# A change to a kernel

A Trainium2 kernel in Tile. Each change is traced through the code before it is run; then its result is given, and at the end why.

## The inputs

From the reference program:

~~~python
D_MODEL = 2048
BATCH = 1
SEQ = 128
DEPTH = 1
DEC_BATCH = 1
DEC_SEQ = 512
PAST_LEN = 128
GRID_W = 64
MIX_W = D_MODEL
GROUP_W = MIX_W // 4
POOL_WINDOWS = (2, 4, 8, 16)
POOL_CH = GROUP_W // len(POOL_WINDOWS)
LRU_W = GROUP_W
LRU_BLOCKS = 8
LRU_BLOCK_W = LRU_W // LRU_BLOCKS
LRU_CONV = 4
LRU_C = 8.0
CM_W = GROUP_W
CM_CONV = 31
NA_HEADS = 8
NA_HEAD_DIM = GROUP_W // NA_HEADS
NA_KH = 8
NA_KW = 16
Q_BLOCK = 128
D_FF = ((8 * D_MODEL // 3 + 255) // 256) * 256
N_MOD = 6
P_POOL = 0
P_LRU_X = P_POOL + GROUP_W
P_LRU_G = P_LRU_X + LRU_W
P_CM = P_LRU_G + LRU_W
P_QKV = P_CM + 2 * CM_W
D_IN = P_QKV + 3 * GROUP_W
EPS = 1e-6
NEG_INF = -1e30
kernel_name = 'hybrid_pool_lru_conv_natten_prefix_step'
~~~

The reference program's inputs, by name, type and shape:

~~~text
x_prompt: float32 [1, 128, 2048]
x_sample: float32 [1, 512, 2048]
cache_k: float32 [1, 1, 128, 8, 64]
cache_v: float32 [1, 1, 128, 8, 64]
state_lru: float32 [1, 1, 2, 512]
c: float32 [1, 2048]
c_ctx: float32 [2048]
w_ada: float32 [1, 2048, 12288]
b_ada: float32 [1, 12288]
g_pre_mix: float32 [1, 2048]
g_post_mix: float32 [1, 2048]
g_pre_ffn: float32 [1, 2048]
g_post_ffn: float32 [1, 2048]
w_in: float32 [1, 2048, 4096]
pool_w: float32 [1, 4, 128, 128]
pool_scale: float32 [1, 512]
lru_conv_w: float32 [1, 4, 512]
lru_conv_b: float32 [1, 512]
lru_gate_w: float32 [1, 2, 2, 8, 64, 64]
lru_gate_b: float32 [1, 2, 2, 512]
lru_lambda: float32 [1, 2, 512]
cm_dw_w: float32 [1, 31, 512]
cm_dw_b: float32 [1, 512]
cm_ln_g: float32 [1, 512]
cm_ln_b: float32 [1, 512]
cm_pw_w: float32 [1, 512, 512]
cm_pw_b: float32 [1, 512]
na_rpb: float32 [1, 8, 15, 31]
w_out: float32 [1, 2048, 2048]
ffn_w1: float32 [1, 2048, 5632]
ffn_w3: float32 [1, 2048, 5632]
ffn_w2: float32 [1, 5632, 2048]
~~~

## The kernel

This version passes the check below. Parts that the changes do not touch are left out, as marked.

~~~python
from contextlib import ExitStack
import concourse.bass as bass
import concourse.tile as tile
from concourse import mybir
from concourse._compat import with_exitstack
F32 = mybir.dt.float32
F32R = mybir.dt.float32r
AF = mybir.ActivationFunctionType
ALU = mybir.AluOpType
AX = mybir.AxisListType
P = 128
D = 2048
TP = 128
TS = 512
T = TP + TS
NT = T // P
KD = D // P
KH = 4
NFF = 44
CF = 4
NC = NFF // CF
XA = 384
EPS = 1e-6
GW = 64
WINDOWS = (2, 4, 8, 16)
SEQS = ((0, TP), (TP, TS))
V_GPM, V_GPF, V_PS, V_LCW, V_LCB, V_LGB, V_LAM, V_H0 = 0, 16, 32, 36, 52, 56, 72, 80
V_DWW, V_DWB, V_LNG, V_LNB, V_PWB, V_BADA = 88, 212, 216, 220, 224, 228
NV = 228 + 96
def f32(ap):
    return ap.bitcast(F32)
class Stream:
    def __init__(self, nc, pools, part_pools):
        self.nc, self.pools, self.part_pools = nc, pools, part_pools
        self.items, self.pieces = [], []
        self.loaded = self.cut = self.at = 0
        self.ahead = 0
        self.out = {k: 0 for k in pools}
        self.part_out = [0] * len(part_pools)
        self.raw, self.parts = {}, {}
    def add(self, src, dims, split, where="raw"):
        j = len(self.items)
        self.items.append((src, dims, split, where))
        self.pieces += [(j, 0), (j, 1)] if split else [(j, None)]
    @staticmethod
    def size(dims):
        n = 1
        for x in dims:
            n *= x
        return n
    def view(self, t, dims):
        v = t[:, 0:self.size(dims)]
        if len(dims) == 2:
            v = v.rearrange("p (a b) -> p a b", a=dims[0])
        if len(dims) == 3:
            v = v.rearrange("p (a b c) -> p a b c", a=dims[0], b=dims[1])
        return v
    def load(self):
        while self.loaded < len(self.items):
            src, dims, split, where = self.items[self.loaded]
            pool, most = self.pools[where]
            if self.out[where] >= most:
                return
            t = pool().tile([P, 1024], F32, tag="raw", name=f"raw{self.loaded}")
            self.nc.sync.dma_start(out=self.view(t, dims), in_=src)
            self.raw[self.loaded] = t
            self.out[where] += 1
            self.loaded += 1
    def cut_ahead(self, upto):
        while self.cut <= upto and self.cut < len(self.pieces):
# ... lines 71 to 74 left out
            if split:
# ... lines 76 to 82 left out
                hi = pool.tile([P, 512], F32R, tag="hi", name=f"hi{self.cut}")
                lo = pool.tile([P, 512], F32R, tag="lo", name=f"lo{self.cut}")
                self.nc.scalar.copy(hi[:, 0:n], t)
                self.nc.vector.tensor_tensor(out=lo[:, 0:n], in0=t, in1=f32(hi[:, 0:n]), op=ALU.subtract)
                self.parts[self.cut] = (hi, lo, i)
                self.part_out[i] += 1
                if half:
                    self.raw.pop(j)
                    self.out[where] -= 1
            self.cut += 1
    def take(self, hold=0):
        i = self.at
        for j in [j for j in self.parts if j < i - hold]:
            self.part_out[self.parts.pop(j)[2]] -= 1
        for j in [j for j in self.raw if not self.items[j][2] and j < self.pieces[i][0]]:
            self.raw.pop(j)
            self.out[self.items[j][3]] -= 1
        self.load()
        self.cut_ahead(i)
        self.load()
        self.cut_ahead(i + self.ahead)
        self.load()
        self.at += 1
        j, half = self.pieces[i]
        src, dims, split, where = self.items[j]
        if split:
            hi, lo, _ = self.parts[i]
            d = (dims[0] // 2,) + tuple(dims[1:])
            return self.view(hi, d), self.view(lo, d)
        return self.view(self.raw[j], dims)
@with_exitstack
def backbone(ctx: ExitStack, tc: tile.TileContext, a, outs):
    nc = tc.nc
    y_all, o_k, o_v, o_st = outs
    pool = lambda name, bufs=1, **kw: ctx.enter_context(tc.tile_pool(name=name, bufs=bufs, **kw))
# ... lines 118 to 122 left out
    resid = rctx.enter_context(tc.tile_pool(name="resid", bufs=1, side="right"))
    ps = pool("ps", 8, space=bass.MemoryType.PSUM)
    dram = pool("dram", 1, space=bass.MemoryType.DRAM)
    def bank(name):
        return ps.tile([P, 512], F32, tag="b", name=name)
    def mm(out, lhsT, rhs, start, stop):
        nc.tensor.matmul(out=out, lhsT=lhsT, rhs=rhs, start=start, stop=stop)
    vec = const.tile([P, NV], F32, name="vec")
    cst = const.tile([P, P + 96], F32, name="cst")
    ident = cst[:, 0:P]
    ones = const.tile([P, 1], F32, name="ones")
    eps = const.tile([P, 1], F32, name="eps")
    cs = const.tile([P, KD, 32], F32, name="cs")
    S1 = const.tile([P, KD, 2], F32, name="S1")
    H1 = const.tile([P, KD, 2], F32, name="H1")
    S2 = const.tile([P, KD, 2], F32, name="S2")
    H2 = const.tile([P, KD, 2], F32, name="H2")
    gm1 = const.tile([P, 512], F32, name="gm1")
    gm2 = const.tile([P, 512], F32, name="gm2")
    lc = const.tile([P, 2, 8], F32, name="lc")
    sm = const.tile([P, 8, 8], F32, name="sm")
    ssq = const.tile([P, NT, 8], F32, name="ssq")
    smallp = pool("smallp")
    mask = cst[:, P:P + 96].rearrange("p (t j) -> p t j", t=3)
    RhG = [resid.tile([P, 4, T], F32R, name=f"RhG{k}") for k in range(KD // 4)]
    RlG = [resid.tile([P, 4, T], F32R, name=f"RlG{k}") for k in range(KD // 4)]
    Rh = [RhG[k // 4][:, k % 4, :] for k in range(KD)]
    Rl = [RlG[k // 4][:, k % 4, :] for k in range(KD)]
    HALF = (slice(0, XA), slice(XA, T))
    pools = {}
    def scope(name, bufs=1, **kw):
        c = ExitStack()
        return c.enter_context(tc.tile_pool(name=name, bufs=bufs, **kw)), c
    def small(name):
        return smallp.tile([P, 1], F32, tag="r", name=name, bufs=12)
    def rsqrt_steps(r, v, t):
        nc.scalar.activation(out=r, in_=v, func=AF.Sqrt)
        nc.vector.reciprocal(out=r, in_=r)
        yield
        nc.vector.tensor_tensor(out=t, in0=v, in1=r, op=ALU.mult)
        nc.vector.tensor_tensor(out=t, in0=t, in1=r, op=ALU.mult)
        yield
        nc.vector.tensor_scalar(out=t, in0=t, scalar1=-0.5, scalar2=1.5, op0=ALU.mult, op1=ALU.add)
        nc.vector.tensor_tensor(out=r, in0=r, in1=t, op=ALU.mult)
    def rsqrt(r, v, t):
        for _ in rsqrt_steps(r, v, t):
            pass
    def token_sum(b, src, first, last):
        for t in range(NT):
            mm(b[:, t:t + 1], src[:, t * P:(t + 1) * P], ones, first, last)
    def spread(v, name):
        bs = [bank(name + "a"), bank(name + "b")]
        for t in range(NT):
            b, c = (bs[0], t) if t < 3 else (bs[1], t - 3)
            mm(b[:, c * P:(c + 1) * P], v[:, t:t + 1].to_broadcast([P, P]), ident, True, True)
        return bs
    ud = dram.tile([32, P, T], F32, name="ud")
    x2d = dram.tile([NT, P, D], F32, name="x2d")
    more = {"n": 0}
    class Count:
        def __init__(self, key):
            self.key = key
        def __gt__(self, n):
            return more[self.key] > n
# ... lines 187 to 189 left out
    ada6 = w_ada.rearrange("(k p) (m c) -> k p m c", p=P, m=6)
    def ada_item(m0, sub, k):
        return (ada6[k, :, m0:m0 + 2, sub * 512:(sub + 1) * 512], (2, 512), False, "ada" if m0 == 0 else "raw")
    def gate_item(m, half, k):
        return (ada6[k, :, m, half * 1024:(half + 1) * 1024], (1024,), False)
    order = []
    for i in range(4):
        order += [("ca", i, 12 + i), ("cg", i, 16 + i)]
    for i in range(4):
        order += [("lx", i, 4 + i), ("lg", i, 8 + i)]
    for i in range(4):
        order += [("q", i, 20 + i), ("k", i, 24 + i), ("v", i, 28 + i)]
    for i in range(4):
        order += [("pl", i, i)]
    KC0 = 4
    TAPS = 3
    N_KEPT = 8
    first_order = [order[n][2] for n in range(31, -1, -1)]
    def step(items, emit):
        for it in items:
            st.add(*it)
        return emit
    def add(pairs):
        return [step(items, emit) for items, emit in pairs]
    def merge(main, side, upto=None):
        upto = upto or len(main)
        out, j = [], 0
        for i, m in enumerate(main):
            out.append(m)
            e = min(len(side), (len(side) * (i + 1) + upto - 1) // upto)
            out += side[j:e]
            j = e
        return out + side[j:]
    fillers = []
    def advance(n=1):
        for _ in range(n):
            for f in list(fillers):
                try:
                    next(f)
                except StopIteration:
                    fillers.remove(f)
    def drain():
        while fillers:
            advance()
    acc_bank = {}
    def ada_steps(m0, sub, dS, dH, vg, then=None):
        def one(k):
            def emit():
                g = st.take()
                if k == 0:
                    acc_bank[m0, sub] = bank(f"ada{m0}_{sub}")
                b = acc_bank[m0, sub]
                for j in range(4):
                    mm(b[32 * j:32 * j + 32, 0:256], cs[:, k, :],
                       g[:, j // 2, 256 * (j % 2):256 * (j % 2) + 256], k == 0, k == KD - 1)
                if k == KD - 1:
                    fillers.append(ada_end(m0, sub, dS, dH, vg, then))
            return [ada_item(m0, sub, k)], emit
        return [one(k) for k in range(KD)]
    def ada_end(m0, sub, dS, dH, vg, then):
        b = acc_bank.pop((m0, sub))
        t = rowp.tile([P, 512], F32, tag="row", name=f"am{m0}_{sub}")
        (nc.vector.tensor_copy if m0 == 0 else nc.scalar.copy)(t[:, 0:256], b[:, 0:256])
        yield
        pt = bank(f"at{m0}_{sub}")
# ... lines 255 to 258 left out
        for m, q0, dst in ((m0, 0, dH), (m0 + 1, 2, dS)):
            bias = vec[:, V_BADA + 16 * m + 4 * sub:V_BADA + 16 * m + 4 * sub + 4].rearrange(
                "p (j b o) -> p j b o", b=2, o=1)
            nc.vector.tensor_tensor(
                out=dst[:, ks, :].rearrange("p (j b) c -> p j b c", b=2),
                in0=pv[:, q0:q0 + 2, :, 0:2], in1=bias.to_broadcast([P, 2, 2, 2]), op=ALU.add)
        nc.vector.tensor_scalar(out=dS[:, ks, :], in0=dS[:, ks, :], scalar1=1.0, scalar2=None, op0=ALU.add)
        nc.vector.tensor_tensor(
            out=dS[:, ks, :], in0=dS[:, ks, :],
            in1=vec[:, vg + 4 * sub:vg + 4 * sub + 4].rearrange("p (k o) -> p k o", o=1).to_broadcast([P, 4, 2]),
            op=ALU.mult)
        if then is not None:
            for k in range(4 * sub, 4 * sub + 4):
                then(k)
                yield
    def gate_steps(m, dst, row):
        def one(k, half):
            def emit():
                if k == 0 and half == 0:
                    acc_bank[m] = bank(f"gate{m}")
                if k == KD - 4 and half == 0:
                    rws = [rowp.tile([P, 512], F32, tag="row", name=f"row{m}_{i}") for i in range(2)]
                    for i in range(2):
                        nc.gpsimd.dma_start(out=rws[i], in_=a["rows"][row, i])
                    acc_bank[m, "rows"] = rws
                b = acc_bank[m]
                g = st.take()
                for j in range(2):
                    q = 2 * half + j
                    mm(b[32 * q:32 * q + 32, :], cs[:, k, :], g[:, 512 * j:512 * j + 512],
                       k == 0, k == KD - 1)
                if k == KD - 1 and half == 1:
                    b = acc_bank.pop(m)
                    rws = acc_bank.pop((m, "rows"))
                    nc.vector.tensor_tensor(out=dst, in0=b, in1=rws[0], op=ALU.add)
                    nc.vector.tensor_tensor(out=dst, in0=dst, in1=rws[1], op=ALU.mult)
            return [gate_item(m, half, k)], emit
        return [one(k, half) for k in range(KD) for half in range(2)]
# ... lines 297 to 299 left out
    def gemm_b(b0, b1, hi, lo, ks, first, last):
        for kk, k in enumerate(ks):
            s0, s1 = first and kk == 0, last and kk == len(ks) - 1
            for w, r, x, y in ((hi, Rh, s0, False), (hi, Rl, False, False), (lo, Rh, False, s1)):
                if b0 is not None:
                    mm(b0[:, 0:XA], w[:, kk, :], r[k][:, 0:XA], x, y)
                if b1 is not None:
                    mm(b1[:, 0:T - XA], w[:, kk, :], r[k][:, XA:T], x, y)
    def sb(name):
        return pools["s"].tile([P, T], F32, tag="s", name=name)
    def part_load(n):
        if n >= N_KEPT and n < 32:
            f = order[n][2]
            t = sb(f"u{f}")
            nc.sync.dma_start(out=t, in_=ud[f])
            parts[f] = t
    def first_step(i):
        fs = first_order[2 * i:2 * i + 2]
        def emit(e):
            hi, lo = st.take()
            f = fs[e]
            b0, b1 = bank(f"w{f}a"), bank(f"w{f}b")
            gemm_b(b0, b1, hi[:, 0], lo[:, 0], range(KC0), True, True)
            t = sb(f"u{f}")
            nc.scalar.copy(t[:, 0:XA], b0[:, 0:XA])
            nc.scalar.copy(t[:, XA:T], b1[:, 0:T - XA])
            if 2 * i + e < 32 - N_KEPT:
                nc.gpsimd.dma_start(out=ud[f], in_=t)
            else:
                parts[f] = t
            advance()
        src = a["w_in"][i * 2:i * 2 + 2, :, 0:KC0, :].rearrange("f p k c -> p f k c")
        def both():
            emit(0)
            emit(1)
        return [(src, (2, KC0, P), True)], both
    def last_step(n):
        kind, i, f = order[n]
        def emit(g):
            if g == 0:
                part_load(n + 1)
                acc_bank["w"] = (bank(f"w{f}a"), bank(f"w{f}b"))
            b0, b1 = acc_bank["w"]
            k0 = KC0 + 6 * g
            hi, lo = st.take()
            gemm_b(b0, b1, hi, lo, range(k0, k0 + 3), g == 0, False)
            advance()
            hi, lo = st.take()
            gemm_b(b0, b1, hi, lo, range(k0 + 3, k0 + 6), False, g == 1)
            if g == 1:
                t = parts.pop(f)
                if kind == "q":
                    o = sb(f"q{i}")
                    nc.vector.tensor_tensor(out=o[:, 0:P], in0=b0[:, 0:P], in1=t[:, 0:P], op=ALU.add)
                    ov = o[:, P:T].rearrange("p (t r c) -> p r t c", t=4, r=8)
                    tv = t[:, P:T].rearrange("p (r t c) -> p r t c", t=4, r=8)
                    nc.vector.tensor_tensor(
                        out=ov[:, 0:4], in0=b0[:, P:XA].rearrange("p (r t c) -> p r t c", t=4, r=4),
                        in1=tv[:, 0:4], op=ALU.add)
                    nc.vector.tensor_tensor(
                        out=ov[:, 4:8], in0=b1[:, 0:T - XA].rearrange("p (r t c) -> p r t c", t=4, r=4),
                        in1=tv[:, 4:8], op=ALU.add)
                    t = o
                else:
                    nc.vector.tensor_tensor(out=t[:, 0:XA], in0=b0[:, 0:XA], in1=t[:, 0:XA], op=ALU.add)
                    nc.vector.tensor_tensor(out=t[:, XA:T], in0=b1[:, 0:T - XA], in1=t[:, XA:T], op=ALU.add)
                    if kind == "cg":
                        nc.scalar.activation(out=t, in_=t, func=AF.Sigmoid)
                u[kind, i] = t
                ready[kind, i] = True
        it = lambda g: [(a["w_in"][31 - n, :, KC0 + 6 * g:KC0 + 6 * g + 6, :], (6, P), True)]
        return [(it(0), lambda: emit(0)), (it(1), lambda: emit(1))]
    def put_y(k, b0, b1, func, bias, scale):
        tmp = sb(f"y{k}")
        for b, s in ((b0, HALF[0]), (b1, HALF[1])):
            n = s.stop - s.start
            kw = {} if bias is None else {"bias": bias}
            nc.scalar.activation(out=Rh[k][:, s], in_=b[:, 0:n], func=func, scale=scale, **kw)
            nc.scalar.activation(out=tmp[:, s], in_=b[:, 0:n], func=func, scale=scale, **kw)
        nc.vector.tensor_tensor(out=Rl[k], in0=tmp, in1=f32(Rh[k]), op=ALU.subtract)
    def put_f32(k, t):
        nc.scalar.copy(Rh[k], t)
        nc.vector.tensor_tensor(out=Rl[k], in0=t, in1=f32(Rh[k]), op=ALU.subtract)
    Y_CM, Y_POOL, Y_ATT, Y_LRU = 0, 4, 8, 12
    row_of = {Y_POOL: 0, Y_LRU: 4, Y_CM: 8, Y_ATT: 12}
    y_att, y_lru = {}, {}
    def attention():
        raws, combs, vtoks, kvps = {}, {}, {}, {}
        def load_raw(hp):
            r_ = sb(f"rpb{hp}")[:, 0:512].rearrange("p (e x) -> p e x", e=2)
            nc.gpsimd.dma_start(out=r_, in_=a["rpb"][:, 2 * hp:2 * hp + 2, :])
            raws[hp] = r_
        def pre(hp):
            r_ = raws.pop(hp)
            comb = pools["x"].tile([P, 3, 512], F32, tag="comb", name=f"comb{hp}")
# ... lines 395 to 413 left out
            vtok = pools["x"].tile([P, 8, P], F32, tag="vtok", name=f"vtok{hp}", bufs=2)
            kvp = pools["x"].tile([P, 2, P], F32, tag="kvp", name=f"kvp{hp}", bufs=2)
# ... lines 416 to 431 left out
        def cols(t):
            return (0, 24) if t == 0 else (16 * t - 8, 24 if t == 3 else 32)
        def score(hp, t):
# ... lines 435 to 447 left out
            prs = [pools["x"].tile([P, 384], F32, tag="pr", name=f"pr{hp}_{t}_{e}", bufs=2) for e in range(2)]
            s4s = [pools["x"].tile([P, 4], F32, tag="s4", name=f"s4{hp}_{t}_{e}", bufs=6) for e in range(2)]
# ... lines 450 to 481 left out
        def turn(hp, t, prs):
            res = []
            for e in range(2):
                pr = prs[e]
                pb = bank(f"pt{hp}_{t}_{e}")
                pt = pools["x"].tile([P, 384], F32, tag="ptt", name=f"ptt{hp}_{t}_{e}", bufs=2)
# ... lines 488 to 550 left out
    def conv():
        for i in range(4):
# ... lines 553 to 559 left out
            side = pools["x"].tile([P, T], F32, tag="side", name=f"side{i}", bufs=2)
# ... lines 561 to 564 left out
            for n, d in enumerate([d for d in range(-15, 16) if d]):
                for s0, m in SEQS:
# ... lines 567 to 571 left out
                    else:
                        t = pools["x"].tile([P, TS], F32, tag="tap", name=f"tap{i}_{n}_{s0}", bufs=4)
# ... lines 574 to 580 left out
    def conformer_end():
        pw = pools["x"].tile([P, 4, 512], F32, tag="pw", name="pw")
# ... lines 583 to 607 left out
        v, rs, t = sb("cv"), sb("crs"), sb("crt")
# ... lines 609 to 617 left out
        for _ in range(2):
# ... lines 619 to 650 left out
        def mix_(g):
            o = outs_.pop(g)
            bs = [bank(f"pl{g}a"), bank(f"pl{g}b")]
            for h, s in enumerate(HALF):
                mm(bs[h][:, 0:s.stop - s.start], pwt[:, g, :], o[:, s], True, True)
            put_y(Y_POOL + g, bs[0], bs[1], AF.Copy, None, vec[:, V_PS + g:V_PS + g + 1])
# ... lines 657 to 666 left out
    def lru():
        x_ = pools["x"]
        xb, hf, gws, ri, ms_ = {}, {}, {}, {}, {}
        def load_gw(d):
            for g in range(2):
                gw = sb(f"gw{d}{g}")[:, 0:512].rearrange("p (i c) -> p i c", i=4)
                nc.gpsimd.dma_start(out=gw, in_=a["gate_w"][:, 8 * d + 4 * g:8 * d + 4 * g + 4, :])
                gws[d, g] = gw
        def gates(d, i):
            for g in range(2):
                idx = (d * 2 + g) * 4 + i
                bs = [bank(f"lg{idx}a"), bank(f"lg{idx}b")]
                for h, s in enumerate(HALF):
                    mm(bs[h][:, 0:s.stop - s.start], gws[d, g][:, i, :], xb[i][:, s], True, True)
                o = x_.tile([P, T], F32, tag="l", name=f"lr{idx}", bufs=8)
                for h, s in enumerate(HALF):
                    nc.scalar.activation(out=o[:, s], in_=bs[h][:, 0:s.stop - s.start], func=AF.Sigmoid,
                                         bias=vec[:, V_LGB + idx:V_LGB + idx + 1])
                ri[i, g] = o
        def decays(d, i):
            c = d * 4 + i
            m_ = sb(f"lm{c}")
            nc.scalar.activation(out=m_, in_=ri[i, 0], func=AF.Tanh, scale=lc[:, 1, c:c + 1])
            nc.scalar.activation(out=ri[i, 0], in_=ri[i, 0], func=AF.Exp, scale=lc[:, 0, c:c + 1])
            nc.gpsimd.tensor_tensor(out=ri[i, 1], in0=ri[i, 1], in1=xb[i], op=ALU.mult)
            if d == 1:
                xb.pop(i)
            ms_[i] = m_
        def scan(d, i):
# ... lines 696 to 699 left out
            for s0, n in SEQS:
                s = slice(s0, s0 + n) if d == 0 else (
                    slice(s0 + n - 1, s0 - 1 if s0 else None, -1))
                init = vec[:, V_H0 + d * 4 + i:V_H0 + d * 4 + i + 1] if s0 else 0.0
                nc.vector.tensor_tensor_scan(out=h[:, s], data0=a_[:, s], data1=m_[:, s], initial=init,
                                             op0=ALU.mult, op1=ALU.add)
            e = TP - 1 if d == 0 else 0
            nc.gpsimd.dma_start(out=o_st[d, i * P:(i + 1) * P].rearrange("(p o) -> p o", o=1), in_=h[:, e:e + 1])
            if d == 0:
                hf[i] = h
            else:
                nc.gpsimd.tensor_tensor(out=hf[i], in0=hf[i], in1=h, op=ALU.add)
                nc.gpsimd.tensor_tensor(out=hf[i], in0=hf[i], in1=u.pop(("lg", i)), op=ALU.mult)
                y_lru[i] = hf.pop(i)
        load_gw(0)
        for i in range(4):
            while not ready.get(("lx", i)):
                yield
            x = u.pop(("lx", i))
            o = sb(f"xb{i}")
            w = vec[:, V_LCW + 4 * i:V_LCW + 4 * i + 4]
# ... lines 721 to 728 left out
            xb[i] = o
            x = None
            yield
            if i:
# ... lines 733 to 736 left out
        for d in range(2):
# ... lines 738 to 742 left out
            for i in range(4):
                nc.scalar.activation(out=ms_[i], in_=ms_[i], func=AF.Sqrt)
            yield
            if d == 0:
                while not ready.get(("lg", 3)):
                    yield
                for i in range(4):
                    nc.scalar.activation(out=u["lg", i], in_=u["lg", i], func=AF.Gelu_apprx_tanh)
                for i in range(4):
                    scan(0, i)
# ... lines 753 to 762 left out
    def mixers():
        pools["x"], c = scope("mixp")
        yield from conv()
        yield from conformer_end()
        c.close()
        pools["x"], c = scope("lrup")
        yield from lru()
        c.close()
        pools["x"], c = scope("attp")
        yield from attention()
        c.close()
# ... lines 774 to 777 left out
    nc.vector.memset(ones, 1.0)
    nc.vector.memset(eps, EPS)
    pools["s"], s_ctx = scope("sp", 24)
    pools["ada"], ada_ctx = scope("adap", 5)
# ... lines 782 to 784 left out
    nc.scalar.activation(out=cs.rearrange("p k (r c) -> p k r c", c=2), in_=ctv.to_broadcast([P, KD, 16, 2]),
                         func=AF.Silu)
    xt = []
    for k in range(KD):
        t = sb(f"xT{k}")
        nc.sync.dma_start(out=t, in_=a["xT"][k])
        xt.append(t)
    def h_low(k):
        nc.vector.tensor_tensor(out=Rl[k], in0=xt[k], in1=f32(Rh[k]), op=ALU.subtract)
        xt[k] = None
    def h_make(k):
        t = xt[k]
        for cond, s in ((0, slice(0, TP)), (1, slice(TP, T))):
            nc.vector.tensor_scalar(out=t[:, s], in0=t[:, s], scalar1=S1[:, k, cond:cond + 1],
                                    scalar2=H1[:, k, cond:cond + 1], op0=ALU.mult, op1=ALU.add)
        nc.scalar.copy(Rh[k], t)
        if k % 4:
            h_low(k - 1)
        if k % 4 == 3:
            h_low(k)
    def norms():
        for k in range(4, KD):
            nc.vector.tensor_tensor(out=xt[k], in0=xt[k], in1=rs1, op=ALU.mult)
            if k % 2:
                yield
    p_ada0 = add(ada_steps(0, 0, S1, H1, V_GPM, h_make))
    ada1 = [x for sub in (1, 2, 3) for x in ada_steps(0, sub, S1, H1, V_GPM, h_make)]
    p_c0 = add(merge([first_step(i) for i in range(16)], ada1, 14))
    rest = gate_steps(2, gm1, 0)
    for sub in range(4):
        rest += ada_steps(3, sub, S2, H2, V_GPF)
    p_c1 = add(merge([x for n in range(32) for x in last_step(n)], rest))
    is_main = [not any(e is y for _, y in rest) for e in p_c1]
    kgroups = []
    for y0 in (Y_CM, Y_LRU, Y_ATT, Y_POOL):
        for h in range(2):
            kgroups.append((y0 + 2 * h, row_of[y0] // 2 + h))
    wbank, mix, gbank = {}, {}, {}
    def wout_step(n, gi, ts):
        y0, kg = kgroups[gi]
        def emit():
            if gi == 0:
                for t in ts:
                    wbank[t] = bank(f"wo{n}_{t}")
            for kk in range(2):
                hi, lo = st.take()
                k = y0 + kk
                s0, s1 = gi == 0 and kk == 0, gi == 7 and kk == 1
                for t in ts:
                    tt = slice(t * P, (t + 1) * P)
                    mm(wbank[t], Rh[k][:, tt], hi[:, 0, :], s0, False)
                    mm(wbank[t], Rh[k][:, tt], lo[:, 0, :], False, False)
                    mm(wbank[t], Rl[k][:, tt], hi[:, 0, :], False, s1)
                    if s1:
                        b = wbank.pop(t)
                        cc = slice(n * 512, n * 512 + 512)
                        if t not in mix:
                            mix[t] = pools["x"].tile([P, D], F32, tag="mix", name=f"mix{t}", bufs=5)
                        nc.vector.tensor_copy(mix[t][:, cc], b)
                        jk = pools["x"].tile([P, 512], F32, tag="jk", name=f"jk{n}_{t}")
                        nc.scalar.activation(out=jk, in_=b, func=AF.Square, accum_out=ssq[:, t, n:n + 1])
                advance(2 if ts == (3, 4) else 1)
        src = w_out[kg * 256:(kg + 1) * 256, n * 512:(n + 1) * 512].rearrange("(k p) c -> p k c", p=P)
        return [(src, (2, 512), True)], emit
    gate2 = gate_steps(5, gm2, 1)
    p_wo = [add([wout_step(0, gi, range(NT)) for gi in range(8)])]
    p_wo.append(add(merge([wout_step(1, gi, range(NT)) for gi in range(8)], gate2[0:8])))
    p_wo.append(add(merge([wout_step(2, gi, range(NT)) for gi in range(8)], gate2[8:16])))
    p_wo.append(add(merge([wout_step(3, gi, (0, 1, 2)) for gi in range(8)], gate2[16:20])))
    p_wo.append(add(merge([wout_step(3, gi, (3, 4)) for gi in range(8)], gate2[20:32])))
    gh, gl, acc, hb, late = {}, {}, {}, {}, []
    def ff1_step(f, which, kh, part="XY"):
        wsrc = w1 if which == 0 else w3
        def emit():
            key = f, which
            if kh == 0:
                b = hb.get(key, [None, None])
                for i, p_ in enumerate("XY"):
                    if p_ in part:
                        b[i] = bank(f"h{which}_{f}{p_}")
                hb[key] = b
            b0, b1 = hb[key]
            for h in range(2):
                hi, lo = st.take()
                k0 = kh * 8 + h * 4
                gemm_b(b0 if "X" in part else None, b1 if "Y" in part else None, hi, lo,
                       range(k0, k0 + 4), k0 == 0, k0 == 12)
                advance(1)
            if kh == 1 and "Y" in part:
                hb.pop(key)
                fp = pools["x"]
                if which == 0:
                    s = fp.tile([P, T], F32, tag="si", name=f"si{f}", bufs=2)
                    nc.scalar.activation(out=s[:, 0:XA], in_=b0[:, 0:XA], func=AF.Silu)
                    nc.scalar.activation(out=s[:, XA:T], in_=b1[:, 0:T - XA], func=AF.Silu)
                    hb["s"] = s
                else:
                    s = hb["s"]
                    nc.vector.tensor_tensor(out=s[:, 0:XA], in0=b0[:, 0:XA], in1=s[:, 0:XA], op=ALU.mult)
                    nc.vector.tensor_tensor(out=s[:, XA:T], in0=b1[:, 0:T - XA], in1=s[:, XA:T], op=ALU.mult)
                    gh[f] = fp.tile([P, T], F32R, tag="gh", name=f"gh{f}", bufs=6)
                    gl[f] = fp.tile([P, T], F32R, tag="gl", name=f"gl{f}", bufs=6)
                    nc.scalar.copy(gh[f], s)
                    nc.vector.tensor_tensor(out=gl[f], in0=s, in1=f32(gh[f]), op=ALU.subtract)
        return [(wsrc[f, :, kh * 8:kh * 8 + 8, :], (8, P), True)], emit
    def ff2_step(c, n, kg):
        r0 = (c * CF + 2 * kg) * P
        cc = slice(n * 512, n * 512 + 512)
        last = c == NC - 1
        by_tile = last and n >= 2
        def evac(t, n):
            b = wbank.pop(t)
            cc = slice(n * 512, n * 512 + 512)
            if c == 0:
                if t not in acc:
                    acc[t] = pools["x"].tile([P, D], F32, tag="acc", name=f"acc{t}", bufs=5)
                nc.scalar.copy(acc[t][:, cc], b)
            else:
                nc.vector.tensor_tensor(out=acc[t][:, cc], in0=b, in1=acc[t][:, cc], op=ALU.add)
            if last:
                jk = pools["x"].tile([P, 512], F32, tag="jk", name=f"jf{n}_{t}")
                nc.scalar.activation(out=jk, in_=acc[t][:, cc], func=AF.Square, accum_out=ssq[:, t, n:n + 1])
                nc.vector.tensor_tensor(out=acc[t][:, cc], in0=acc[t][:, cc], in1=G2[:, 0 if t == 0 else 1, cc],
                                        op=ALU.mult)
                if n == 3:
                    final(t)
        def part(t, kk, hi, lo):
            tt = slice(t * P, (t + 1) * P)
            f = c * CF + kk
            mm(wbank[t], gh[f][:, tt], hi[:, 0, :], kk == 0, False)
            mm(wbank[t], gh[f][:, tt], lo[:, 0, :], False, False)
            mm(wbank[t], gl[f][:, tt], hi[:, 0, :], False, kk == 3)
        def emit():
            for h in range(2):
                kk = 2 * kg + h
                if by_tile:
                    late.append(st.take(hold=len(late)))
                    continue
                hi, lo = st.take()
                for t in range(NT):
                    if kk == 0:
                        wbank[t] = bank(f"f2_{c}_{n}_{t}")
                    part(t, kk, hi, lo)
                    if kk == 3:
                        evac(t, n)
                advance(1)
            if len(late) == 8:
                for t in range(NT):
                    for i in range(8):
                        if i % 4 == 0:
                            wbank[t] = bank(f"f2l_{i}_{t}")
                        part(t, i % 4, *late[i])
                        if i % 4 == 3:
                            evac(t, 2 + i // 4)
        return [(w2[r0:r0 + 256, cc].rearrange("(k p) c -> p k c", p=P), (2, 512), True)], emit
    def final(t):
        rs = rms_scale(t, 4, f"f{t}")
        for n in range(4):
            cc = slice(n * 512, n * 512 + 512)
            if n == 0:
                nc.gpsimd.tensor_scalar(out=acc[t][:, cc], in0=acc[t][:, cc], scalar1=rs, scalar2=None, op0=ALU.mult)
                nc.gpsimd.tensor_tensor(out=acc[t][:, cc], in0=acc[t][:, cc], in1=x2s[t][:, cc], op=ALU.add)
            else:
                nc.vector.scalar_tensor_tensor(out=acc[t][:, cc], in0=acc[t][:, cc], scalar=rs, in1=x2s[t][:, cc],
                                               op0=ALU.mult, op1=ALU.add)
            if n % 2:
                cw = slice((n - 1) * 512, (n + 1) * 512)
                nc.sync.dma_start(out=y_all[t * P:(t + 1) * P, cw], in_=acc[t][:, cw])
    def rms_scale(t, n, name, at=0):
        v, r, w = small("v" + name), small("r" + name), small("w" + name)
        nc.vector.tensor_reduce(out=v, in_=ssq[:, t, at:at + n], axis=AX.X, op=ALU.add)
        nc.vector.tensor_scalar(out=v, in0=v, scalar1=1.0 / D, scalar2=EPS, op0=ALU.mult, op1=ALU.add)
        rsqrt(r, v, w)
        return r
    def gate_bank(gm, cond, n):
        b = bank(f"gb{cond}_{n}")
        mm(b, ident[:, 32 * n + cond:32 * n + cond + 1].to_broadcast([P, P]), gm, True, True)
        return b
    def gate_rows(gm, to):
        for cond in to:
            for n in range(4):
                nc.scalar.copy(to[cond][:, n * 512:(n + 1) * 512], gate_bank(gm, cond, n))
            yield
    XYF = [(0, 0), (0, 1), (1, 0), (1, 1)]
    p_x = add([ff1_step(f, wh, kh, "X") for f, wh in XYF for kh in range(2)])
    p_y = add([ff1_step(f, wh, kh, "Y") for f, wh in XYF for kh in range(2)])
    ff = []
    for c in range(NC + 1):
        g1 = []
        if c < NC:
            for f in range(c * CF, c * CF + CF):
                if f >= 2:
                    g1 += [ff1_step(f, wh, kh) for wh in range(2) for kh in range(2)]
        g2 = [] if c == 0 else [ff2_step(c - 1, n, kg) for n in range(4) for kg in range(2)]
        if c < NC:
            ff.append(add(g1[0:4] + g2 + g1[4:]))
        else:
            ff.append(add(g2))
    def run(lst):
        for e in lst:
            e()
    def decay():
        lam = vec[:, V_LAM:V_LAM + 8]
        z, s_, q_, p_, m_ = (sm[:, i, :] for i in range(5))
        nc.vector.tensor_scalar(out=m_, in0=lam, scalar1=-1.0, scalar2=None, op0=ALU.mult)
        nc.vector.tensor_tensor(out=z, in0=lam, in1=m_, op=ALU.max)
        yield
        nc.scalar.activation(out=z, in_=z, func=AF.Exp, scale=-1.0)
        nc.vector.tensor_scalar(out=s_, in0=z, scalar1=2.0, scalar2=None, op0=ALU.add)
        yield
        nc.vector.reciprocal(out=s_, in_=s_)
# ... lines 996 to 1000 left out
        for n in (13, 11, 9, 7, 5, 3, 1):
            nc.vector.tensor_tensor(out=p_, in0=p_, in1=q_, op=ALU.mult)
            nc.vector.tensor_scalar(out=p_, in0=p_, scalar1=1.0 / n, scalar2=None, op0=ALU.add)
            yield
        nc.vector.tensor_tensor(out=p_, in0=p_, in1=s_, op=ALU.mult)
        nc.vector.tensor_scalar(out=m_, in0=m_, scalar1=0.0, scalar2=None, op0=ALU.max)
        yield
        nc.vector.scalar_tensor_tensor(out=p_, in0=p_, scalar=2.0, in1=m_, op0=ALU.mult, op1=ALU.add)
        nc.vector.tensor_scalar(out=lc[:, 0, :], in0=p_, scalar1=-8.0, scalar2=None, op0=ALU.mult)
        yield
        nc.vector.tensor_scalar(out=lc[:, 1, :], in0=p_, scalar1=4.0, scalar2=0.0, op0=ALU.mult, op1=ALU.max)
# ... lines 1012 to 1015 left out
    for k in range(KD):
        sq = sb(f"sq{k}")
        nc.scalar.activation(out=sq, in_=xt[k], func=AF.Square)
        if k:
            nc.vector.tensor_tensor(out=sq, in0=sq, in1=sq_, op=ALU.add)
        sq_ = sq
    run(p_ada0[:5])
    token_sum(b, sq_, True, True)
    v1, r1, w1_ = (sm[:, 5 + i, 0:NT] for i in range(3))
    nc.vector.tensor_scalar(out=v1, in0=b[:, 0:NT], scalar1=1.0 / D, scalar2=EPS, op0=ALU.mult, op1=ALU.add)
    rsqrt(r1, v1, w1_)
    for h, b in enumerate(spread(r1, "rs1")):
        nc.scalar.copy(rs1[:, HALF[h]], b[:, 0:HALF[h].stop - HALF[h].start])
    for k in range(4):
        nc.vector.tensor_tensor(out=xt[k], in0=xt[k], in1=rs1, op=ALU.mult)
    run(p_ada0[5:])
    advance(3)
    st.cut_ahead(st.at + 1)
    drain()
    st.ahead = 12
    fillers += [norms(), decay()]
    run(p_c0)
    drain()
    ada_ctx.close()
    fillers += [mixers()]
    pool_f = pooling()
    for e, main in zip(p_c1, is_main):
        e()
        if main:
            advance()
            if ready.get(("v", 3)) and pool_f not in fillers and not ready.get("pool"):
                fillers.append(pool_f)
                ready["pool"] = True
    ready["w_in"] = True
    for i in range(4):
        put_f32(Y_LRU + i, y_lru.pop(i))
    run(p_wo[0][0:4])
    drain()
    for i in range(4):
        put_f32(Y_ATT + i, y_att.pop(i))
    s_ctx.close()
    pools["x"], x_ctx = scope("xp")
    pools["part"], part_ctx = scope("partx", 4)
    more["n"] = 4
    run(p_wo[0][4:])
    run(p_wo[1])
    G = pools["x"].tile([P, D], F32, tag="G", name="G")
    fillers.append(gate_rows(gm1, {1: G}))
    run(p_wo[2])
    drain()
    dgs = {}
    def chain_a(t):
        xp = pools["x"]
        rs = rms_scale(t, 4, f"m{t}")
        for n in range(4):
            cc = slice(n * 512, n * 512 + 512)
            x = xp.tile([P, 512], F32, tag="xt", name=f"xm{t}_{n}", bufs=5)
            nc.sync.dma_start(out=x, in_=a["x"][t * P:(t + 1) * P, cc])
            g = G[:, cc] if t else gate_bank(gm1, 0, n)
            nc.vector.scalar_tensor_tensor(out=mix[t][:, cc], in0=mix[t][:, cc], scalar=rs, in1=g,
                                           op0=ALU.mult, op1=ALU.mult)
            e = nc.gpsimd if n % 2 == 0 else nc.vector
            e.tensor_tensor(out=mix[t][:, cc], in0=mix[t][:, cc], in1=x, op=ALU.add)
            if n == 1:
                yield
        nc.gpsimd.dma_start(out=x2d[t], in_=mix[t])
        for n in range(4):
            cc = slice(n * 512, n * 512 + 512)
            jk = xp.tile([P, 512], F32, tag="jk", name=f"jm{n}_{t}")
            nc.scalar.activation(out=jk, in_=mix[t][:, cc], func=AF.Square, accum_out=ssq[:, t, 4 + n:5 + n])
        yield
        r2 = rms_scale(t, 4, f"n{t}", 4)
        dg = xp.tile([P, P], F32, tag="dg", name=f"dg{t}", bufs=2)
        nc.vector.tensor_scalar(out=dg, in0=ident, scalar1=r2, scalar2=None, op0=ALU.mult)
        dgs[t] = dg
        yield
    def chain_b(t):
        cond = 0 if t == 0 else 1
        xp = pools["x"]
        dg = dgs.pop(t)
        tt = slice(t * P, (t + 1) * P)
        for kq in range(4):
            b = bank(f"tp{t}_{kq}")
            for j in range(4):
                k = 4 * kq + j
                mm(b[:, j * P:(j + 1) * P], mix[t][:, k * P:(k + 1) * P], dg, True, True)
            for j in range(4):
                k = 4 * kq + j
                bb = b[:, j * P:(j + 1) * P]
                tmp = xp.tile([P, P], F32, tag="tm", name=f"tm{t}_{k}", bufs=4)
                nc.scalar.activation(out=Rh[k][:, tt], in_=bb, func=AF.Identity, scale=S2[:, k, cond:cond + 1],
                                     bias=H2[:, k, cond:cond + 1])
                nc.vector.tensor_scalar(out=tmp, in0=bb, scalar1=S2[:, k, cond:cond + 1],
                                        scalar2=H2[:, k, cond:cond + 1], op0=ALU.mult, op1=ALU.add)
                nc.vector.tensor_tensor(out=Rl[k][:, tt], in0=tmp, in1=f32(Rh[k][:, tt]), op=ALU.subtract)
            yield
    def chains(ts):
        yield from chain_a(ts[0])
        for i, t in enumerate(ts):
            if i + 1 < len(ts):
                yield from chain_a(ts[i + 1])
            yield from chain_b(t)
    run(p_wo[3])
    fillers.append(chains((0, 1, 2)))
    run(p_wo[4])
    drain()
    fillers.append(chains((3, 4)))
    run(p_x[:-1])
    more["n"] = 0
    run(p_x[-1:])
    drain()
    part_ctx.close()
    x_ctx.close()
    pools["x"], f_ctx = scope("fp")
    run(p_y)
    for c in range(NC):
        run(ff[c])
    rctx.close()
    tailp, t_ctx = scope("tailp", side="right")
    G2 = tailp.tile([P, 2, D], F32, name="G2")
    x2s = []
    for t in range(NT):
        x = tailp.tile([P, D], F32, name=f"x2_{t}")
        nc.gpsimd.dma_start(out=x, in_=x2d[t])
        x2s.append(x)
    fillers.append(gate_rows(gm2, {c: G2[:, c, :] for c in range(2)}))
    pools["part"], part_ctx = scope("partx2", 4, side="right")
    more["n"] = 4
    run(ff[NC])
    more["n"] = 0
    part_ctx.close()
    t_ctx.close()
    f_ctx.close()
    ms.__exit__(None, None, None)
_IN_ORDER = (
    [3, 2, 1, 0] + [x + i for i in range(3, -1, -1) for x in (28, 24, 20)]
    + [x + i for i in range(3, -1, -1) for x in (8, 4)] + [x + i for i in range(3, -1, -1) for x in (16, 12)]
)
_CONST = {}
def _constants():
    import numpy as np
    if not _CONST:
        m = np.full((8, 16, 3, 32), -1e30, np.float32)
        for ty, t in enumerate((0, 1, 3)):
            for cl in range(16):
                s = min(max(16 * t + cl - 8, 0), 48) - (16 * t - 8)
                m[:, cl, ty, s:s + 16] = 0.0
        _CONST["cst"] = np.concatenate([np.eye(128, dtype=np.float32), m.reshape(128, 96)], axis=1)
        inv = np.zeros((4, 640), np.float32)
        for g, w in enumerate(WINDOWS):
# ... lines 1166 to 1171 left out
def _layout(x):
    import numpy as np
    A = {k: np.asarray(v) for k, v in x.items()}
    fm = lambda v, n: np.moveaxis(v.reshape(v.shape[:-1] + (n, 128)), -1, 0).reshape(128, -1)
    o = {}
    xa = np.concatenate([A["x_prompt"][0], A["x_sample"][0]], axis=0)
    o["x"] = xa
    o["xT"] = xa.T.reshape(16, 128, 640)
    o["ct"] = np.stack([A["c_ctx"], A["c"][0]], axis=-1).reshape(16, 128, 2).transpose(1, 0, 2).reshape(128, 32)
    o["w_ada"] = A["w_ada"][0]
    o["w_in"] = A["w_in"][0].reshape(16, 128, 32, 128).transpose(2, 1, 0, 3)[_IN_ORDER]
# ... lines 1183 to 1201 left out
    for i, (m, g) in enumerate(((2, "g_post_mix"), (5, "g_post_ffn"))):
        rows[i, 0] = np.repeat(ba[m * 2048:(m + 1) * 2048].reshape(4, 512), 32, axis=0)
        rows[i, 1] = np.repeat(A[g][0].reshape(4, 512), 32, axis=0)
    o["rows"] = rows
    o["vec"] = np.concatenate([
# ... lines 1207 to 1211 left out
        fm(A["cm_dw_b"][0], 4), fm(A["cm_ln_g"][0], 4), fm(A["cm_ln_b"][0], 4), fm(A["cm_pw_b"][0], 4),
        fm(ba, 96)], axis=1)
    o.update(_constants())
    return o
def kernel(**inputs):
# ... lines 1217 to 1221 left out
    for name, v in _layout(inputs).items():
        v = _np.ascontiguousarray(v)
        arrays[f"in_{name}_dram"] = v
        args[name] = nc.dram_tensor(f"in_{name}_dram", v.shape, mybir.dt.from_np(v.dtype), kind="ExternalInput").ap()
    outs = []
    for i, shape in enumerate(((T, D), (TP, 512), (TP, 512), (2, 512))):
        outs.append(nc.dram_tensor(f"out_{i}_dram", shape, F32, kind="ExternalOutput").ap())
# ... lines 1229 to 1235 left out
~~~

## The check

Each version is built for the chip and then run in the instruction-level simulator with its race detector on. The run must end, and the outputs must be finite and agree with the reference within bounds. A version can fail by a data race, a semaphore race, a deadlock, NaN or inf, wrong values, a read of memory that it has not written, or a refusal by the build. The simulator fills memory that was never written with NaN and refuses most reads of bytes that still belong to an earlier tile. Tile gives a tile its slot at its first write; tiles of one tag take their slots in the order in which the code first writes them, while other ready work may be reordered; a deadlock over slots is found when the kernel is built.

## Change 1, to the kernel above

~~~diff
--- before.py
+++ after.py
@@ -202,7 +202,7 @@
     for i in range(4):
         order += [("pl", i, i)]
     KC0 = 4
-    TAPS = 3
+    TAPS, WAIT = 3, 2
     N_KEPT = 8
     first_order = [order[n][2] for n in range(31, -1, -1)]
     def step(items, emit):
@@ -826,6 +826,9 @@
             if gi == 0:
                 for t in ts:
                     wbank[t] = bank(f"wo{n}_{t}")
+            if gi == 7 and 0 in ts:
+                gbank["G"] = pools["x"].tile([P, 512], F32, tag="g0", name=f"g0_{n}")
+                nc.scalar.copy(gbank["G"], gate_bank(gm1, 0, n))
             for kk in range(2):
                 hi, lo = st.take()
                 k = y0 + kk
@@ -840,19 +843,19 @@
                         cc = slice(n * 512, n * 512 + 512)
                         if t not in mix:
                             mix[t] = pools["x"].tile([P, D], F32, tag="mix", name=f"mix{t}", bufs=5)
-                        nc.vector.tensor_copy(mix[t][:, cc], b)
-                        jk = pools["x"].tile([P, 512], F32, tag="jk", name=f"jk{n}_{t}")
+                        jk = pools["x"].tile([P, 512], F32, tag="tm", name=f"jk{n}_{t}", bufs=3)
                         nc.scalar.activation(out=jk, in_=b, func=AF.Square, accum_out=ssq[:, t, n:n + 1])
-                advance(2 if ts == (3, 4) else 1)
+                        g = gbank.pop("G") if t == 0 else gbank[1][:, cc]
+                        nc.vector.tensor_tensor(out=mix[t][:, cc], in0=b, in1=g, op=ALU.mult)
+                advance()
         src = w_out[kg * 256:(kg + 1) * 256, n * 512:(n + 1) * 512].rearrange("(k p) c -> p k c", p=P)
         return [(src, (2, 512), True)], emit
     gate2 = gate_steps(5, gm2, 1)
     p_wo = [add([wout_step(0, gi, range(NT)) for gi in range(8)])]
-    p_wo.append(add(merge([wout_step(1, gi, range(NT)) for gi in range(8)], gate2[0:8])))
-    p_wo.append(add(merge([wout_step(2, gi, range(NT)) for gi in range(8)], gate2[8:16])))
-    p_wo.append(add(merge([wout_step(3, gi, (0, 1, 2)) for gi in range(8)], gate2[16:20])))
-    p_wo.append(add(merge([wout_step(3, gi, (3, 4)) for gi in range(8)], gate2[20:32])))
-    gh, gl, acc, hb, late = {}, {}, {}, {}, []
+    p_wo.append(add(merge([wout_step(1, gi, range(NT)) for gi in range(8)], gate2[0:12])))
+    for ts, lst in (((0, 1, 2), gate2[12:32]), ((3, 4), [])):
+        p_wo.append(add(merge([wout_step(n, gi, ts) for n in (2, 3) for gi in range(8)], lst)))
+    gh, gl, acc, hb, late, gated = {}, {}, {}, {}, [], {}
     def ff1_step(f, which, kh, part="XY"):
         wsrc = w1 if which == 0 else w3
         def emit():
@@ -904,8 +907,12 @@
             if last:
                 jk = pools["x"].tile([P, 512], F32, tag="jk", name=f"jf{n}_{t}")
                 nc.scalar.activation(out=jk, in_=acc[t][:, cc], func=AF.Square, accum_out=ssq[:, t, n:n + 1])
-                nc.vector.tensor_tensor(out=acc[t][:, cc], in0=acc[t][:, cc], in1=G2[:, 0 if t == 0 else 1, cc],
-                                        op=ALU.mult)
+                g = G2[:, 0 if t == 0 else 1, cc]
+                if n < 2:
+                    (nc.gpsimd if n else nc.vector).tensor_tensor(out=acc[t][:, cc], in0=acc[t][:, cc], in1=g, op=ALU.mult)
+                else:
+                    gated[t, n] = tailp.tile([P, 512], F32, tag="gt", name=f"gt{n}_{t}", bufs=4)
+                    (nc.gpsimd if n == 2 else nc.vector).tensor_tensor(out=gated[t, n], in0=acc[t][:, cc], in1=g, op=ALU.mult)
                 if n == 3:
                     final(t)
         def part(t, kk, hi, lo):
@@ -938,15 +945,21 @@
                             evac(t, 2 + i // 4)
         return [(w2[r0:r0 + 256, cc].rearrange("(k p) c -> p k c", p=P), (2, 512), True)], emit
     def final(t):
-        rs = rms_scale(t, 4, f"f{t}")
-        for n in range(4):
+        e, v, rs, w = small(f"ef{t}"), small(f"vf{t}"), small(f"rf{t}"), small(f"wf{t}")
+        nc.vector.tensor_reduce(out=e, in_=ssq[:, t, 0:3], axis=AX.X, op=ALU.add)
+        nc.vector.tensor_scalar(out=e, in0=e, scalar1=1.0 / D, scalar2=EPS, op0=ALU.mult, op1=ALU.add)
+        nc.vector.tensor_scalar(out=v, in0=ssq[:, t, 3:4], scalar1=1.0 / D, scalar2=e,
+                                op0=ALU.mult, op1=ALU.add)
+        rsqrt(rs, v, w)
+        for n in (2, 3, 0, 1):
             cc = slice(n * 512, n * 512 + 512)
-            if n == 0:
-                nc.gpsimd.tensor_scalar(out=acc[t][:, cc], in0=acc[t][:, cc], scalar1=rs, scalar2=None, op0=ALU.mult)
-                nc.gpsimd.tensor_tensor(out=acc[t][:, cc], in0=acc[t][:, cc], in1=x2s[t][:, cc], op=ALU.add)
+            o = acc[t][:, cc]
+            if n == 0 or (n == 1 and t < NT - 1):
+                nc.scalar.activation(out=o, in_=o, func=AF.Copy, scale=rs)
+                nc.gpsimd.tensor_tensor(out=o, in0=o, in1=x2s[t][:, cc], op=ALU.add)
             else:
-                nc.vector.scalar_tensor_tensor(out=acc[t][:, cc], in0=acc[t][:, cc], scalar=rs, in1=x2s[t][:, cc],
-                                               op0=ALU.mult, op1=ALU.add)
+                nc.vector.scalar_tensor_tensor(out=o, in0=gated.pop((t, n)) if n >= 2 else o, scalar=rs,
+                                               in1=x2s[t][:, cc], op0=ALU.mult, op1=ALU.add)
             if n % 2:
                 cw = slice((n - 1) * 512, (n + 1) * 512)
                 nc.sync.dma_start(out=y_all[t * P:(t + 1) * P, cw], in_=acc[t][:, cw])
@@ -961,8 +974,8 @@
         mm(b, ident[:, 32 * n + cond:32 * n + cond + 1].to_broadcast([P, P]), gm, True, True)
         return b
     def gate_rows(gm, to):
-        for cond in to:
-            for n in range(4):
+        for n in range(4):
+            for cond in to:
                 nc.scalar.copy(to[cond][:, n * 512:(n + 1) * 512], gate_bank(gm, cond, n))
             yield
     XYF = [(0, 0), (0, 1), (1, 0), (1, 1)]
@@ -1057,31 +1070,31 @@
     pools["x"], x_ctx = scope("xp")
     pools["part"], part_ctx = scope("partx", 4)
     more["n"] = 4
+    G = pools["x"].tile([P, D], F32, tag="G", name="G")
+    fillers.append(gate_rows(gm1, {1: G}))
+    gbank[1] = G
     run(p_wo[0][4:])
     run(p_wo[1])
-    G = pools["x"].tile([P, D], F32, tag="G", name="G")
-    fillers.append(gate_rows(gm1, {1: G}))
-    run(p_wo[2])
-    drain()
-    dgs = {}
+    dgs, x_next = {}, {}
+    def x_load(t, n):
+        if t < NT:
+            x = pools["x"].tile([P, 512], F32, tag="xt", name=f"xm{t}_{n}", bufs=4)
+            nc.gpsimd.dma_start(out=x, in_=a["x"][t * P:(t + 1) * P, n * 512:(n + 1) * 512])
+            x_next[t, n] = x
     def chain_a(t):
         xp = pools["x"]
         rs = rms_scale(t, 4, f"m{t}")
         for n in range(4):
             cc = slice(n * 512, n * 512 + 512)
-            x = xp.tile([P, 512], F32, tag="xt", name=f"xm{t}_{n}", bufs=5)
-            nc.sync.dma_start(out=x, in_=a["x"][t * P:(t + 1) * P, cc])
-            g = G[:, cc] if t else gate_bank(gm1, 0, n)
-            nc.vector.scalar_tensor_tensor(out=mix[t][:, cc], in0=mix[t][:, cc], scalar=rs, in1=g,
-                                           op0=ALU.mult, op1=ALU.mult)
-            e = nc.gpsimd if n % 2 == 0 else nc.vector
-            e.tensor_tensor(out=mix[t][:, cc], in0=mix[t][:, cc], in1=x, op=ALU.add)
+            nc.vector.scalar_tensor_tensor(out=mix[t][:, cc], in0=mix[t][:, cc], scalar=rs, in1=x_next.pop((t, n)),
+                                           op0=ALU.mult, op1=ALU.add)
+            x_load(t + 1, n)
             if n == 1:
                 yield
         nc.gpsimd.dma_start(out=x2d[t], in_=mix[t])
         for n in range(4):
             cc = slice(n * 512, n * 512 + 512)
-            jk = xp.tile([P, 512], F32, tag="jk", name=f"jm{n}_{t}")
+            jk = xp.tile([P, 512], F32, tag="tm", name=f"jm{n}_{t}", bufs=3)
             nc.scalar.activation(out=jk, in_=mix[t][:, cc], func=AF.Square, accum_out=ssq[:, t, 4 + n:5 + n])
         yield
         r2 = rms_scale(t, 4, f"n{t}", 4)
@@ -1099,25 +1112,29 @@
             for j in range(4):
                 k = 4 * kq + j
                 mm(b[:, j * P:(j + 1) * P], mix[t][:, k * P:(k + 1) * P], dg, True, True)
+            tm = xp.tile([P, 512], F32, tag="tm", name=f"tm{t}_{kq}", bufs=3).rearrange("p (j c) -> p j c", j=4)
             for j in range(4):
                 k = 4 * kq + j
-                bb = b[:, j * P:(j + 1) * P]
-                tmp = xp.tile([P, P], F32, tag="tm", name=f"tm{t}_{k}", bufs=4)
-                nc.scalar.activation(out=Rh[k][:, tt], in_=bb, func=AF.Identity, scale=S2[:, k, cond:cond + 1],
-                                     bias=H2[:, k, cond:cond + 1])
-                nc.vector.tensor_scalar(out=tmp, in0=bb, scalar1=S2[:, k, cond:cond + 1],
-                                        scalar2=H2[:, k, cond:cond + 1], op0=ALU.mult, op1=ALU.add)
-                nc.vector.tensor_tensor(out=Rl[k][:, tt], in0=tmp, in1=f32(Rh[k][:, tt]), op=ALU.subtract)
+                nc.scalar.activation(out=tm[:, j, :], in_=b[:, j * P:(j + 1) * P], func=AF.Identity,
+                                     scale=S2[:, k, cond:cond + 1], bias=H2[:, k, cond:cond + 1])
+            nc.vector.tensor_copy(RhG[kq][:, :, tt], tm)
+            (nc.gpsimd if kq % 2 else nc.vector).tensor_tensor(
+                out=RlG[kq][:, :, tt], in0=tm, in1=f32(RhG[kq][:, :, tt]), op=ALU.subtract)
             yield
     def chains(ts):
         yield from chain_a(ts[0])
+        for _ in range(WAIT):
+            yield
         for i, t in enumerate(ts):
             if i + 1 < len(ts):
                 yield from chain_a(ts[i + 1])
             yield from chain_b(t)
+    for n in range(4):
+        x_load(0, n)
+    run(p_wo[2])
+    drain()
+    fillers.append(chains((0, 1, 2)))
     run(p_wo[3])
-    fillers.append(chains((0, 1, 2)))
-    run(p_wo[4])
     drain()
     fillers.append(chains((3, 4)))
     run(p_x[:-1])
~~~

### Trace

**Step 1. Hunks in order.**
- `TAPS, WAIT = 3, 2`: a new Python constant.
- `wout_step`: at `gi == 7`, tag "g0" plus one PSUM bank.
- Evacuation: the Square goes to tag "tm" with 3 slots, and the copy becomes a multiply of `b` by a gate into `mix[t]`.
- `p_wo`: five lists become four. Tiles 0..2 take n = 2, 3, then tiles 3, 4 do.
- `evac`: the n >= 2 product goes to `gated`, tag "gt", 4 slots in `tailp`.
- `final`: split sum, column order 2, 3, 0, 1, some work on ScalarE.
- `gate_rows`: n outer, cond inner.
- Main body: `G` filled earlier, and `x_load` with tag "xt", 4 slots.
- `chain_a`: multiply by rs, add x.
- `chain_b`: "tm" [P,512], writes to `RhG` and `RlG`, odd kq on GpSimd.
- `chains`: two extra yields. Run order changed.

**Step 2. Stream order.** Do `take()` calls match the order of `add`? Additions are p_wo[0], [1], [2], [3], then p_x. Runs are p_wo[0][0:4], [0][4:], [1], [2], [3], then p_x. `gate2` is cut 0:12 and 12:32, which is all 32 steps. The first list of the loop merges 16 main steps with 20 gate steps, the second has none. The orders agree. The `rows` tiles are made at step 24 (k = 12, half = 0) and used at step 31, both in p_wo[2]. The bufs of `rowp` are on a left-out line. The tag still serves one such pair here.

**Step 3. Is G written before its first read?** `G` is first read at n = 0, gi = 7, kk = 1, t = 1. The filler `gate_rows(gm1, {1: G})` is added before `run(p_wo[0][4:])`, and `drain()` left no other filler. `advance()` stands inside `for kk`, so gi = 4 gives G columns 0 and 1 and gi = 5 gives columns 2 and 3. All four are written before gi = 7. `gm1` comes from `gate_steps(2, gm1, 0)` in p_c1, which has finished.

**Step 4. Gate of tile 0.** `gbank["G"]` is set when `gi == 7 and 0 in ts`, then popped at `t == 0` under `s1`. This pairs for n = 0 and 1 (range(NT)) and for n = 2 and 3 (ts (0,1,2)). For ts (3,4) neither happens, and `gbank[1][:, cc]` serves. The one slot of "g0" is written again a whole n later, after its reader in code order.

**Step 5. PSUM banks.** Eight slots exist. At n = 1, gi = 7 the count is five `wbank`, one `gate5` and one gate bank: 7. At n = 2, 3 with three tiles it is 3 + 1 + 1. In p_wo[3] two `wbank` stand beside the "tp" bank of `chain_b`. In the tail five `wbank` plus the two gate banks of one advance give 7. The gate bank is separate from the accumulating banks, so its start flag clears no open group; the Trainium skill's PSUM page limits the clear to the bank and the quadrants written. The Square and the multiply both read `b` from different engines, and Tile's bank tracking orders them.

**Step 6. Tile 0..2 chains beside p_wo[3].** Does `chain_b` overwrite operands still needed? `chains((0,1,2))` starts after p_wo[2], when every n of tiles 0..2 is done. p_wo[3] reads `Rh[k][:, tt]` only for t = 3, 4, columns 384..639. `chain_b` writes columns 0..383. Next, p_x reads `r[k][:, 0:XA]`, XA = 384, after `drain()`, while tiles 3 and 4 write 384 upward. p_y follows the last `drain()`. The column sets stay disjoint.

**Step 7. Prefetched x.** `x_load(0, n)` fills four slots. For t = 0, n = 0 the multiply-add pops (0,0), then (1,0) is loaded into the freed slot. At t = 2 the loads for t = 3 are issued, and `chains((3,4))` pops them. At t = 4, `t < NT` is false for 5. Every pop has its key, and each fill waits only on an earlier read.

**Step 8. "tm" slots and `chain_b`.** All "tm" users say bufs=3 and hold 2 KiB. ScalarE makes every first write, and each reader frees its tile without needing a later "tm". Four activations write `tm[:, j, :]`, j = 0..3, so all 512 columns exist before `tensor_copy`. `RhG[kq][:, :, tt]` matches `Rh[k] = RhG[k // 4][:, k % 4, :]`. Is the GpSimd subtraction legal? Its operands `tm`, `f32(RhG...)` and `RlG` are all in SBUF. The output is F32R, of which no earlier GpSimd write is printed. The Trainium skill does not say that an engine is barred from that output dtype, so a small doubt remains.

**Step 9. Left-side space.** `xp`: mix 40960, g0 2048, tm 6144, G 8192, xt 8192, dg 1024, total 66560. `partx`: 4 × (2048 + 2048) = 16384. Sum 82944. The passing code holds `sp` at 24 × 2560 = 61440 with `attp` at comb 6144, vtok 8192, kvp 2048, pr 3072, ptt 3072 and s4, at least 83968. The new stack is lower.

**Step 10. Right-side space.** `tailp`: G2 16384, x2 tiles 40960, gt 4 × 2048 = 8192, sum 65536. With `partx2` 16384 this is 81920. The closed `resid` held 8 × 10240 = 81920. The new stack equals it exactly, beside the same `fp` as in the earlier feed-forward lists, so it fits.

**Step 11. Tail gates.** The order of `gate_rows` changed: is G2 there in time? In ff[NC], n = 0 evacuates at kk = 3, after three advances, so both conds of columns 0..2 exist. The fourth comes right after, before n = 1. The late block starts with all written.

**Step 12. `final`.** `evac(t, 2)` and `evac(t, 3)` set `gated[t, 2]` and `gated[t, 3]` before `final(t)`. Two of four "gt" slots are live per t. `e` = sum of 0..2 over D plus EPS, and `v` adds ssq 3 over D, which equals the old value. Four `small` tiles per t against 12 slots, first written in order e, v, rs, w. `AF.Copy` with a pointer scale already appears in `put_y`. Columns 2 and 3 are written before their store, 0 and 1 before theirs. At t = 4, n = 1 takes the vector branch with `in0 = o`.

**Step 13. Arithmetic of the mixer.** Old: (b·rs·g) + x. New: (b·g)·rs + x, with the Square still taken from `b`. Only rounding differs. The Rh and Rl split now uses one source, `tm`, so the two parts agree.

**Step 14. Weighing.** No step leads to a fault. The riskiest new access is the tile 0..2 write into `RhG`/`RlG` during p_wo[3], closed by the `(3, 4)` token slice in `wout_step`. The tight right-side fit closes on equal bytes. What remains open is the F32R output on GpSimd and the left-out lines. The forecast is a pass.

Verdict before the run: it passes the check (chance of passing: 87 in 100).

### Result

The version passed the check.

## Why change 1 passed

A near version read memory that it had not written, or went out of bounds:

~~~text
RuntimeError: Attempt to read data for sbuf tensor G2_24204 (id: 2918) accessed memory that's potentially conflicting with
  - RhG2_94 (line 147, id: 22)
~~~

From that version to this one:

~~~diff
--- before.py
+++ after.py
@@ -975,8 +975,8 @@
         return b
     def gate_rows(gm, to):
-        for cond in to:
-            for n in range(4):
+        for n in range(4):
+            for cond in to:
                 nc.scalar.copy(to[cond][:, n * 512:(n + 1) * 512], gate_bank(gm, cond, n))
-                yield
+            yield
     XYF = [(0, 0), (0, 1), (1, 0), (1, 1)]
     p_x = add([ff1_step(f, wh, kh, "X") for f, wh in XYF for kh in range(2)])
~~~

The order most easily broken is filling `G2` against its first reads. `gate_rows(gm2, ...)` is only a filler, and `advance(1)` follows each `kk` of `ff2_step` outside the `by_tile` branch. At n = 0, `evac` runs at `kk == 3`, after three advances, and tiles 1 to 4 read `G2[:, 1, 0:512]`. With `for n in range(4)` outside, `for cond in to` inside and one `yield` per n, the first advance writes columns 0..511 of both conditions, and three advances write three column blocks of both. The fourth block follows that evacuation and is needed only in the late block for n = 3.

The near version looped over cond outside and yielded after every copy. Three advances then wrote only condition 0, n = 0, 1, 2; condition 1, n = 0 came with the fifth. Its message names a read of `G2` on bytes that conflict with `RhG2`. `G2` is in `tailp`, opened after `rctx.close()` freed `resid`. The message does not name the instruction; likely it is the gate multiply of tile 1 at n = 0.

The rule, from the check and the message: a read must follow, in the code's order, the write of its bytes; a later write does not serve it. The kernel before the change wrote all four columns of a condition per yield, so two advances sufficed. A chip run is not run.

The trace in hindsight. The forecast was right. Step 11 decided it: three advances before the n = 0 evacuation, both conditions of columns blocks 0 to 2 present, the fourth before n = 1. The recount agrees. The space sums recount to 82944 against 83968 on the left and 81920 against 81920 on the right. Step 14 ranked the `RhG`/`RlG` write as riskiest, while the near failure was the `G2` read closed in step 11. The pass settles for the build and simulator the F32R output on GpSimd (step 8) and the space; it shows nothing about the chip. Step 2 left the slots of `rowp` to an unprinted line.

To carry over. When a generator that fills a tile piecemeal is reordered or its `yield` moved, count the advances that run before each consumer and check that the exact slice read, for every condition index, is among those already written.
